# A change to a kernel

A Trainium2 kernel in raw Bass. Each change is traced through the code before it is run; then its result is given, and at the end why.

## The inputs

From the reference program:

~~~python
D_MODEL = 1024
BATCH = 1
SEQ = 256
DEPTH = 2
NORM_EPS = 1e-6
CONV_WIDTH = 4
DN_HEADS = 4
DN_HEAD_DIM = 128
DN_WIDTH = DN_HEADS * DN_HEAD_DIM
DN_CHUNK = 64
MB_HEADS = 4
MB_HEAD_DIM = 128
MB_WIDTH = MB_HEADS * MB_HEAD_DIM
MB_BLOCK = 256
MB_TOP_K = 3
MB_QUERY_BLOCK = 16
MB_SCALE = MB_HEAD_DIM ** -0.5
ROPE_THETA = 500000.0
ROPE_DIMS = MB_HEAD_DIM // 4
LRU_WIDTH = 512
LRU_GROUPS = 8
LRU_GROUP_DIM = LRU_WIDTH // LRU_GROUPS
LRU_C = 8.0
N_BRANCH = 3
FFN_HIDDEN = -(-8 * D_MODEL // (3 * 256)) * 256
IN_SPLIT_WIDTHS = (DN_WIDTH, DN_WIDTH, DN_WIDTH, DN_WIDTH, DN_HEADS, DN_HEADS,
                   MB_WIDTH, MB_WIDTH, MB_WIDTH, LRU_WIDTH, LRU_WIDTH, N_BRANCH * D_MODEL)
IN_COLS = sum(IN_SPLIT_WIDTHS)
kernel_name = 'hybrid_deltanet_moba_rglru_block'
~~~

The reference program's inputs, by name, type and shape:

~~~text
x: float32 [1, 256, 1024]
norm_mix: float32 [2, 1024]
w_in: float32 [2, 1024, 7688]
b_gate: float32 [2, 3072]
dn_conv: float32 [2, 4, 1536]
dn_a_log: float32 [2, 4]
dn_dt_bias: float32 [2, 4]
dn_norm: float32 [2, 128]
dn_out: float32 [2, 512, 1024]
mb_out: float32 [2, 512, 1024]
lru_conv_w: float32 [2, 4, 512]
lru_conv_b: float32 [2, 512]
lru_w_r: float32 [2, 8, 64, 64]
lru_b_r: float32 [2, 512]
lru_w_i: float32 [2, 8, 64, 64]
lru_b_i: float32 [2, 512]
lru_lambda: float32 [2, 512]
lru_out: float32 [2, 512, 1024]
w_o: float32 [2, 1024, 1024]
norm_ffn: float32 [2, 1024]
ffn_in: float32 [2, 1024, 5632]
ffn_down: float32 [2, 2816, 1024]
norm_final: float32 [1024]
~~~

## The kernel

This version passes the check below. Parts that the changes do not touch are left out, as marked.

~~~python
from contextlib import ExitStack
import numpy as np
import concourse.bass as bass
from concourse import mybir
F32 = mybir.dt.float32
F32R = mybir.dt.float32r
I32 = mybir.dt.int32
ALU = mybir.AluOpType
ACT = mybir.ActivationFunctionType
AX = mybir.AxisListType.X
P = 128
D = 1024
T = 256
L = 2
# ... lines 15 to 17 left out
TAPS = 4
EPS = 1e-6
FFN = 2816
KT = D // P
HALF = 1024
C_IN = 30
C_Y = 6
C_WO = 4
PAIRS = FFN // 256
C_FFN = 3 * PAIRS
CH = C_IN + C_Y + C_WO + C_FFN
NH = 2 * CH
FFN0 = C_IN + C_Y + C_WO
# ... lines 31 to 33 left out
MV0 = 26
CONVS, LX = (2, 3, 0, 1, 4, 5), (12, 13)
# ... lines 36 to 39 left out
TQ, TK, TV, TMQ, TMK, TMV, TLX, TLY, TZ, TG = 0, 4, 8, 12, 16, 20, 24, 28, 32, 36
NT = 60
OFF = {}
def _place(names):
    at = 0
    for name, n in names:
        OFF[name] = at
        at += n
    return at
NPAR = _place([("conv", 16 * TAPS), ("convb", 4), ("br", 4), ("bi", 4), ("lam", 4),
# ... lines 50 to 56 stand in the diff
NCON = _at
class Signal:
    def __init__(self, sem, name, known):
        self.sem, self.name = sem, name
        self.marks = known.get(name, {})
        self.n, self.new, self.layer = 0, {}, -1
    def up(self, step=None, layer=None):
        self.n += 1
        if step is not None:
            self.mark(step, layer)
        return self.sem, 1
    def mark(self, step, layer=None):
        self.new[self.layer if layer is None else layer, step] = self.n
    def at(self, layer, step):
# ... lines 71 to 77 stand in the diff
            return ctx.enter_context(nc.sbuf_tensor(name, shape, dt))
        def sem(name):
            return ctx.enter_context(nc.semaphore(name))
        raw = sb("raw", [P, RING, HALF])
        whi = sb("whi", [P, RING, HALF], F32R)
        wlo = sb("wlo", [P, RING, HALF], F32R)
        x = sb("x", [P, 2, D])
        ahi = sb("ahi", [P, KT, T], F32R)
        alo = sb("alo", [P, KT, T], F32R)
        proj = sb("proj", [P, NT, T])
# ... lines 88 to 96 stand in the diff
        Rm = sb("Rm", [P, 8, SUB])
        inv = sb("inv", [P, 8, P])
        attnT = sb("attnT", [P, 8, P])
        Vb = sb("Vb", [P, 8, HD])
        Kend = sb("Kend", [P, HEADS, HD])
        small = sb("small", [P, 308])
        wab = sb("wab", [P, KT, 16], F32R)
# ... lines 104 to 112 stand in the diff
        AC = Signal(sem("scalar_done"), "ac", known)
        PO = Signal(sem("gpsimd_done"), "po", known)
        signals = (PE, DV, AC, PO)
        block = ctx.enter_context(nc.Block())
        def c_(name, n=None, p=slice(0, P)):
            return con[p, CON[name]:CON[name] + n]
        def p_(name, i=0, n=1, p=slice(0, P)):
            return par[p, OFF[name] + i:OFF[name] + i + n]
        sm = {}
        at = 0
# ... lines 123 to 130 left out
        def tiles(t, n, p=slice(0, P)):
            return proj[p, t:t + n, :]
        def flat(ap):
            return ap.rearrange("p a b -> p (a b)")
# ... lines 135 to 140 left out
        def each(ap, n):
            return ap.unsqueeze(2).broadcast_to([ap.shape[0], ap.shape[1], n])
        ROT, AB, E1, NC, N01, CM, XM = 48, 44, 36, 40, 42, 44, 46
        SQJ, XS = 52, 36
        PR, PT, VTOK = 48, 54, 8
# ... lines 146 to 148 left out
        JUNK, FINAL, XW = 44, TZ, 8
        lower, upper = slice(0, 64), slice(64, 128)
        halves = ((0, lower), (1, upper))
        def b3(i, g):
            return bank[i][:, :].rearrange("p (g c) -> p g c", g=g)
# ... lines 154 to 164 left out
        TH, HID = 0, 4
# ... lines 166 to 178 left out
            return bank[FM.index(c) % 2]
        def in_copied(c):
            if c in CONVS:
                return DV, ("conv", CONVS.index(c))
# ... lines 183 to 190 stand in the diff
        def _(sp):
            def load(m):
# ... lines 193 to 203 stand in the diff
            sp.dma_start(con[:, :], consts).then_inc(loaded_con, 16)
            load(4)
            for l in range(L):
                if l:
                    sp.wait_ge(*AC.at(l - 1, ("in", 29)))
                    sp.wait_ge(*DV.at(l - 1, ("mixed", 3)))
                sp.dma_start(par[:, :], params[l]).then_inc(loaded_par, 16)
                for k in range(NH):
                    if l * NH + k + RING < NM:
                        load(l * NH + k + RING)
# ... lines 214 to 221 stand in the diff
        def _(pe):
            def products(dst, wcol, m, hi, lo, first, last):
                pe.matmul(dst, whi_of(m)[:, wcol], hi, start=first, stop=False, skip_group_check=True)
                pe.matmul(dst, whi_of(m)[:, wcol], lo, start=False, stop=False, skip_group_check=True)
                return pe.matmul(dst, wlo_of(m)[:, wcol], hi, start=False, stop=last, skip_group_check=True)
            def wait_split(l, k):
                pe.wait_ge(*DV.at("w", ("lo", l * NH + k)))
            def cols(j):
                return slice(j * P, (j + 1) * P)
            def by_output(l, k, dst, start_kt):
                for i in range(4):
                    kt = start_kt + i
# ... lines 234 to 237 left out
            def y_half(l, k, base):
                c = k // 2 - C_IN
                br = c % 3
                for i in range(2):
                    kt = (k % 2) * 2 + i
# ... lines 243 to 247 left out
            def by_tokens(l, k, hi, lo, first):
                m = l * NH + k
                for t in range(2):
                    tok = slice(t * P, (t + 1) * P)
# ... lines 252 to 257 left out
            def by_tokens_last(l, k, hi, lo, between):
                for t in range(2):
                    tok = slice(t * P, (t + 1) * P)
# ... lines 261 to 273 left out
            def gate_up_first(l, k, q, between):
                for t in range(2):
                    tok = slice(t * P, (t + 1) * P)
                    for h in range(2):
                        m = l * NH + k - 1 + h
                        for n in range(2):
                            kt, col = 2 * (q - 1 + h) + n, slice(n * 512, (n + 1) * 512)
                            pe.wait_ge(*DV.at(l, ("ffn", "lo", t, kt)))
# ... lines 282 to 295 left out
            def gate_up(l, k, j, q):
                m = l * NH + k
                for t in range(2):
                    tok = slice(t * P, (t + 1) * P)
# ... lines 300 to 302 left out
                    for n in range(2):
                        kt, col = 2 * q + n, slice(n * 512, (n + 1) * 512)
# ... lines 305 to 312 left out
                else:
                    PE.mark(("bulk", k))
            def turn_hidden(l, j):
                for t in range(2):
# ... lines 317 to 336 stand in the diff
                m, tok = l * NH + k, slice(t * P, (t + 1) * P)
                for n in range(2):
                    kt, col = 2 * q + n, slice(n * 512, (n + 1) * 512)
                    if k < 4:
                        pe.wait_ge(*DV.at(l, ("mix", "lo", t, kt)))
                    pe.matmul(dst, ahi[:, kt, tok], whi_of(m)[:, col], start=kt == 0, stop=False, skip_group_check=True)
                    pe.matmul(dst, ahi[:, kt, tok], wlo_of(m)[:, col], start=False, stop=False, skip_group_check=True)
                    ins = pe.matmul(dst, alo[:, kt, tok], whi_of(m)[:, col], start=False, stop=kt == KT - 1, skip_group_check=True)
# ... lines 345 to 366 left out
                if q < 3:
                    ins.then_inc(*PE.up(("bulk", k)))
                else:
                    PE.mark(("bulk", k))
# ... lines 371 to 391 stand in the diff
                    pe.wait_ge(*DV.at(l, "gcol"))
                    pe.wait_ge(*DV.at(l, ("zs", 1)))
                    for g in range(8):
                        ins = turn(4, g, sm["gcol"][:, g:g + 1].broadcast_to([P, P]))
# ... lines 396 to 408 left out
                if k == 15:
                    pe.wait_ge(*AC.at(l, "dif"))
                    for g in range(8):
                        h, m = divmod(g, 2)
                        tok = proj[:, TK + h, m * P:(m + 1) * P]
                        ins = exact(b3(4 + g // 4, 4)[:, g % 4, :], tok, tok)
                    ins.then_inc(*PE.up("kk"))
                if k == 21:
                    pe.wait_ge(*AC.at(l, "kend"))
                    for g in range(8):
                        h, m = divmod(g, 2)
# ... lines 420 to 426 stand in the diff
                        h, m = divmod(g, 2)
                        ins = turn(2, g, proj[:, TV + h, m * P:(m + 1) * P])
                    ins.then_inc(*PE.up("vT"))
# ... lines 430 to 453 left out
                if k == 31:
# ... lines 455 to 457 left out
                    for h in range(HEADS):
                        exact(b3(6, 4)[:, h, :], proj[:, TMQ + h, 0:P], proj[:, TMK + h, 0:P])
                        ins = exact(bank[2 + h // 2][:, (h % 2) * T:(h % 2 + 1) * T], proj[:, TMQ + h, P:T], proj[:, TMK + h, :])
                    ins.then_inc(*PE.up("scores"))
                if k == 35:
                    pe.wait_ge(*DV.at(l, "probs"))
# ... lines 464 to 470 stand in the diff
                    vt, pt = wide(VTOK, 4), wide(PT, 6)
                    for h in range(HEADS):
                        d0 = bank[2 + h // 2][:, (h % 2) * T:(h % 2) * T + P]
                        d1 = bank[2 + h // 2][:, (h % 2) * T + P:(h % 2 + 1) * T]
                        exact(d0, vt[:, h, :], pt[:, h, :])
                        exact(d1, vt[:, h, :], pt[:, 4 + 2 * h, :], True, False)
                        ins = exact(d1, vt[:, 4 + h, :], pt[:, 5 + 2 * h, :], False, True)
# ... lines 478 to 523 left out
                        for m in range(2):
                            ins = turn(6, 2 * h + m, wide(OZ, 4)[:, 4 * m + h, :])
                    ins.then_inc(*PE.up("oT"))
# ... lines 527 to 536 stand in the diff
                        if k == 0:
                            z_tokens(l)
                        side(l, k)
                        continue
                    wait_split(l, k)
                    if MV0 <= k < MV0 + 4:
# ... lines 543 to 598 left out
        def _(act):
            def hi(m):
                act.wait_ge(*landed(m))
                if m >= RING:
                    act.wait_ge(*PE.at((m - RING) // NH, ("bulk", (m - RING) % NH)))
                act.copy(whi_of(m), raw_of(m)).then_inc(*AC.up(("hi", m), "w"))
            def square(l, t, c):
                act.activation(flat(tiles(JUNK + 4 * t + 2 * c, 2)), x[:, t, c * 512:(c + 1) * 512], ACT.Square,
                               accum_out=sm["s4"][:, 2 * t + c:2 * t + c + 1]).then_inc(*AC.up(("sq4", t, c)))
            def x_round(l, step, nidx, t, kts):
# ... lines 609 to 624 stand in the diff
                hi(l * NH + AHEAD - 1 if l else 0)
                x_scaled(l, 0)
                x_round(l, "mix", 2 * l, 0, (0, 1))
                if l == 0:
                    hi(1)
                x_round(l, "mix", 2 * l, 0, (2, 3, 4, 5))
                if l == 0:
                    hi(2)
# ... lines 633 to 639 stand in the diff
                if l == 0:
                    hi(3)
                x_scaled(l, 1)
                x_round(l, "mix", 2 * l, 1, range(KT))
            def ffn_norm(l):
                for t in range(2):
                    x_round(l, "ffn", 2 * l + 1, t, range(KT))
                for t in range(2):
                    squares("ffn", t)
            def wab_hi(l):
                if l == 0:
                    act.wait_ge(loaded_ab, 16)
                act.copy(wab[:, :, 0:8], rab[:, l, :, :]).then_inc(*AC.up("wabh"))
# ... lines 653 to 655 left out
            def taps(l, k):
                if k in CONV_AT:
# ... lines 658 to 661 left out
                    for i in range(2):
                        act.activation(tmp[:, c % 2, i * T:(i + 1) * T], in_bank(CONVS[c])[:, i * T:(i + 1) * T], ACT.Copy,
                                       scale=p_("conv", TAPS * (2 * CONVS[c] + i) + 3)).then_inc(*AC.up(("tap", c)))
                if k in (AT[12] + 2, AT[13] + 2):
# ... lines 666 to 669 left out
                    for i in range(2):
                        t = 2 * (c - 12) + i
                        act.activation(proj[:, XC + t, :], in_bank(c)[:, i * T:(i + 1) * T], ACT.Identity, bias=p_("convb", t),
                                       scale=p_("conv", TAPS * (12 + t) + 3)).then_inc(*AC.up(("xtap", c - 12)))
            def side(l, k):
                if k == 0:
                    wab_hi(l)
                if k == 3:
                    act.wait_ge(loaded_par, l * 16 + 16)
                    act.activation(sm["anex"], p_("alog", 0, 4), ACT.Exp).then_inc(*AC.up("anex"))
                if k == 5:
                    act.wait_ge(*DV.at(l, "aabs"))
                    act.activation(sm["e"], sm["vabs"], ACT.Exp, scale=-1.0).then_inc(*AC.up())
                    act.activation(sm["bcol"], sm["bcol"], ACT.Tanh, scale=0.5).then_inc(*AC.up("aexp"))
                if k - 1 in CONV_AT:
                    c = CONV_AT.index(k - 1)
                    act.wait_ge(*DV.at(l, ("conv", c)))
                    act.activation(tmq[:, :], tmp[:, c % 2, :], ACT.Tanh, scale=0.5).then_inc(*AC.up(("tanh", c)))
                if k == 12:
                    act.wait_ge(*PE.at(l, "gbc"))
                    for g in range(8):
                        act.activation(wide(E1, 4)[:, g, :], b3(4 + g // 4, 4)[:, g % 4, :], ACT.Identity, bias=sm["gneg"][:, g:g + 1]).then_inc(*AC.up("dif"))
                    act.activation(sm["egc"], sm["gcol"], ACT.Exp).then_inc(*AC.up())
                if k == 13:
                    act.wait_ge(*PO.at(l, "causal"))
# ... lines 695 to 702 left out
                if k == 16:
                    act.wait_ge(*DV.at(l, "decay"))
                    for h in range(HEADS):
                        act.activation(Kend[:, h, :], b3(6 + h // 2, 4)[:, 2 * h % 4, :], ACT.Copy, scale=wide(E1, 4)[:, 2 * h, P - 1:P]).then_inc(*AC.up("kend"))
                if 20 <= k <= 29 and k % 2 == 0:
                    act.wait_ge(*PE.at(l, ("X", (k - 20) // 2)))
                    act.copy(mat(XM), b3(4, 8)).then_inc(*AC.up(("xcopy", (k - 20) // 2)))
                if k == 30:
                    act.wait_ge(*PE.at(l, "XN"))
                    act.copy(mat(XM)[upper, :, :], b3(4, 8)[upper, :, :]).then_inc(*AC.up("xn"))
# ... lines 713 to 719 stand in the diff
                        act.activation(Vb[:, g, :], b3(2 + g // 4, 4)[:, g % 4, :], ACT.Copy, scale=sm["vsc"][:, g:g + 1]).then_inc(*AC.up("vb"))
                if k in (AT[6] + 2, AT[7] + 2, AT[8] + 2, AT[9] + 2, AT[14] + 2, AT[15] + 2):
# ... lines 722 to 728 stand in the diff
                if k == 33:
                    act.wait_ge(*DV.at(l, "rowmax"))
                    pr = flat(tiles(PR, 6))
                    for g in range(8):
                        a, b = (g * P, g * P + P) if g < 4 else (512 + (g - 4) * T, 512 + (g - 3) * T)
                        act.activation(pr[:, a:b], pr[:, a:b], ACT.Exp, bias=sm["mx"][:, g:g + 1], scale=HD ** -0.5,
                                       accum_out=sm["rs"][:, g:g + 1]).then_inc(*AC.up())
                    AC.mark("exp")
                if k == 32:
                    act.wait_ge(*PE.at(l, ("vn", 0)))
                    act.copy(flat(tiles(VN0, 2)), bank[7][:, :]).then_inc(*AC.up(("vn", 0)))
                if k == 36:
                    act.wait_ge(*PE.at(l, "pT"))
                    for i in range(3):
                        act.copy(flat(tiles(PT + 2 * i, 2)), bank[(2, 3, 5)[i]][:, :]).then_inc(*AC.up("pcopy"))
                if k == 38:
                    act.wait_ge(*PE.at(l, "pv"))
                    for i in range(2):
                        act.copy(flat(bhi[:, 4 + 2 * i:6 + 2 * i, :]), bank[2 + i][:, :]).then_inc(*AC.up())
                    AC.mark("mbhi")
                if k == 4:
                    for t in range(2):
                        act.wait_ge(*PE.at(l, ("z", t)))
                        act.activation(flat(tiles(ZT + 2 * t, 2)), bank[4 + t][:, :], ACT.Tanh, scale=0.5).then_inc(*AC.up(("tz", t)))
                if k == 37:
                    act.wait_ge(*PE.at(l, ("vn", 1)))
                    act.copy(flat(tiles(VN1, 2)), bank[7][:, :]).then_inc(*AC.up(("vn", 1)))
                if k in (41, 43):
                    w, dst, bias = ("wi", TI, "bih") if k == 41 else ("wr", TR, "brh")
                    act.wait_ge(*PE.at(l, w))
                    for t in range(4):
                        act.activation(proj[:, dst + t, :], bank[2 + t // 2][:, (t % 2) * T:(t % 2 + 1) * T], ACT.Tanh,
                                       bias=sm[bias][:, t:t + 1], scale=0.5).then_inc(*AC.up())
# ... lines 762 to 770 left out
                if k == 44:
                    act.wait_ge(*AC.last())
                    for t in range(4):
                        act.activation(proj[:, A0 + t, :], proj[:, TR + t, :], ACT.Exp,
                                       bias=sm["sp4n"][:, t:t + 1], scale=sm["sp4n"][:, t:t + 1]).then_inc(*AC.up())
                if k == 45:
                    act.wait_ge(*AC.last())
                    for t in range(4):
                        act.activation(proj[:, TR + t, :], proj[:, TR + t, :], ACT.Tanh,
                                       bias=sm["sp2"][:, t:t + 1], scale=sm["sp2"][:, t:t + 1]).then_inc(*AC.up())
                    AC.mark("a0")
                if k == 43:
                    act.wait_ge(*PE.at(l, "oT"))
                    for i in range(2):
                        act.activation(flat(bhi[:, 2 * i:2 * i + 2, :]), bank[6 + i][:, :], ACT.Copy, scale=sm["nwh"]).then_inc(*AC.up(("dnhi", i)))
# ... lines 786 to 791 left out
                if k == 53:
                    act.wait_ge(*DV.at(l, "gelu_in"))
                    act.activation(tiles(TI, 4), tiles(TI, 4), ACT.Tanh, scale=float(np.sqrt(2 / np.pi))).then_inc(*AC.up("gelu_t"))
                if k == 56:
                    act.wait_ge(*DV.at(l, "lru_f"))
                    act.activation(bhi[:, 8:12, :], tiles(TI, 4), ACT.Copy, scale=0.25).then_inc(*AC.up("lruhi"))
                c = (k - 2) // 2
                if k % 2 == 0 and 18 <= c <= 29:
                    act.wait_ge(*PE.at(l, ("bulk", k - 1)))
                    for i in range(2):
                        t = 2 * c + i
                        act.activation(proj[:, t, :], in_bank(c)[:, i * T:(i + 1) * T], ACT.Tanh, bias=sm["bgh"][:, t - TG:t - TG + 1],
                                       scale=0.5).then_inc(*AC.up())
                    AC.mark(("in", c))
                if 66 <= k <= 72 and (k - 66) % 6 == 0:
                    for f in range(2):
                        i = 2 * ((k - 66) // 6) + f
                        act.wait_ge(*DV.at(l, ("mixf", i)))
                        act.activation(ahi[:, 2 * i:2 * i + 2, :], tiles(MIX + 2 * i, 2), ACT.Copy, scale=0.5).then_inc(*AC.up(("mixhi", i)))
                if k == 2 * FFN0:
                    ffn_norm(l)
                for j in range(PAIRS):
                    if k == 2 * FFN0 + ffn_done(j):
                        if j == 0:
                            act.wait_ge(*DV.at(l, "scales"))
                        for t in range(2):
                            act.wait_ge(*PE.at(l, ("gu", j, t)))
                            act.activation(proj[:, TH + 2 * (j % 2) + t, :], gu_bank(j, t)[:, 0:256], ACT.Tanh,
                                           scale=sm["hr"][:, t:t + 1]).then_inc(*AC.up(("ftanh", j, t)))
                    if k == 2 * FFN0 + ffn_turned(j):
                        act.wait_ge(*PE.at(l, ("hT", j)))
                        act.copy(flat(bhi[:, 2 * (j % 2):2 * (j % 2) + 2, :]), bank[3][:, :]).then_inc(*AC.up(("hidhi", j)))
            AC.layer = 0
            for l in range(L):
                AC.layer = l
                mix_norm(l)
                for k in range(NH):
                    if k == 2 * FFN0:
                        side(l, k)
                    taps(l, k)
                    if l * NH + k + AHEAD < NM and k != NH - 1:
                        hi(l * NH + k + AHEAD)
                    if k != 2 * FFN0:
# ... lines 835 to 847 stand in the diff
                ins.then_inc(*DV.up(name))
                return DV.n
            def settle(back=0):
                dv.wait_ge(*DV.last(back))
            def lo(m):
                dv.wait_ge(*AC.at("w", ("hi", m)))
# ... lines 854 to 868 left out
                step(dv.tensor_tensor(wab[:, :, 8:16], rab[:, l, :, :], wab[:, :, 0:8], ALU.subtract), "wab")
# ... lines 870 to 888 left out
            def conv(l, srcs, dsts, ws, done):
                for s in (1, 2, 3):
                    for i in range(2):
                        if s > 1:
                            settle(1)
                        step(dv.scalar_tensor_tensor(out=dsts[i][:, s:T], in0=srcs[i][:, 0:T - s], scalar=par[:, ws[i] + 3 - s:ws[i] + 4 - s],
                                                     in1=dsts[i][:, s:T], op0=ALU.mult, op1=ALU.add), done)
            def x_add(l, step_name, k, t, c):
                dv.wait_ge(*PE.at(l - 1 if step_name == "mix" else l, ("acc", k, t, c)))
                cols = slice(c * 512, (c + 1) * 512)
                step(dv.tensor_tensor(x[:, t, cols], bank[4 + 2 * t + c][:, :], x[:, t, cols], ALU.add), (step_name, "x", t, c))
            def x_split(l, name, nidx, t, kts):
# ... lines 901 to 932 stand in the diff
                        x_add(l, "mix", NH - 1, t, c)
                add(0, 0)
                add(0, 1)
                root(l, 0)
# ... lines 937 to 944 left out
                x_split(l, "mix", 2 * l, 0, (2, 3, 4, 5))
                if l == 0:
                    lo(2)
                x_split(l, "mix", 2 * l, 0, (6, 7))
                root(l, 1)
                x_scaled(l, 1)
# ... lines 951 to 976 stand in the diff
            def side(l, k):
                if k == 0:
                    wab_lo(l)
                if k == 5:
                    dv.wait_ge(loaded_par, l * 16 + 16)
                    step(dv.tensor_scalar(sm["v"][:, 0:4], p_("lam", 0, 4), -1.0, None, ALU.mult))
                    step(dv.tensor_scalar(sm["brh"], p_("br", 0, 4), 0.5, None, ALU.mult))
                    step(dv.tensor_scalar(sm["bih"], p_("bi", 0, 4), 0.5, None, ALU.mult))
                    step(dv.tensor_scalar(sm["bgh"], p_("bg", 0, 24), 0.5, None, ALU.mult))
# ... lines 986 to 1000 stand in the diff
                    step(dv.tensor_tensor(sm["vabs"], sm["v"], sm["s"], ALU.max), "aabs")
                if k == 7:
                    dv.wait_ge(*AC.at(l, "aexp"))
# ... lines 1004 to 1060 left out
                    step(dv.tensor_tensor(Rm[:, :, :], over(c_("eye", SUB), 8), Rm[:, :, :], ALU.subtract))
# ... lines 1062 to 1131 left out
                    step(dv.tensor_tensor(r, r, over(c_("cos", 256, slice(0, 32)), 4), ALU.mult))
# ... lines 1133 to 1135 left out
                    step(dv.tensor_tensor(s, s, over(c_("sin", 256, slice(0, 32)), 4), ALU.mult), ("cossin", k == 25))
# ... lines 1137 to 1140 left out
                if k == 32:
                    dv.wait_ge(*PE.at(l, "scores"))
                    pr = flat(tiles(PR, 6))
                    p0 = pr[:, 0:512].rearrange("p (h k) -> p h k", h=4)
                    step(dv.tensor_tensor(p0, b3(6, 4), over(c_("causal", 128), 4), ALU.add))
# ... lines 1146 to 1149 left out
                        step(dv.tensor_tensor(p1[:, :, P:T], s1[:, :, P:T], over(c_("causal", 128), 2), ALU.add), "masked")
                if k == 33:
                    pr = flat(tiles(PR, 6))
# ... lines 1153 to 1158 left out
                if k == 34:
# ... lines 1160 to 1162 left out
                    pr = flat(tiles(PR, 6))
# ... lines 1164 to 1241 left out
                for j in range(PAIRS):
                    if k == 2 * FFN0 + ffn_done(j):
                        for t in range(2):
# ... lines 1245 to 1248 left out
                            step(dv.scalar_tensor_tensor(out=proj[:, HID + 2 * (j % 2) + t, :], in0=th, scalar=sm["s2r"][:, t:t + 1],
                                                         in1=gu_bank(j, t)[:, 256:512], op0=ALU.mult, op1=ALU.mult), ("hid", j, t))
                    if k == 2 * FFN0 + ffn_turned(j):
                        b = slice(2 * (j % 2), 2 * (j % 2) + 2)
                        dv.wait_ge(*AC.at(l, ("hidhi", j)))
                        step(dv.tensor_tensor(flat(blo[:, b, :]), bank[3][:, :], flat(bhi[:, b, :]).bitcast(F32), ALU.subtract), ("hidden", j))
            HSM = UU
# ... lines 1256 to 1263 stand in the diff
                mix_update(l)
                for k in range(NH):
                    if k == 2 * FFN0 + 2:
                        rnorm(l, "ffn")
                        settle()
                        step(dv.tensor_scalar(sm["hr"], sm["nr"], 0.5, None, ALU.mult))
                        step(dv.scalar_tensor_tensor(out=sm["s2r"], in0=sm["nr"], scalar=0.5, in1=sm["nr"], op0=ALU.mult, op1=ALU.mult), "scales")
# ... lines 1271 to 1273 left out
                    for m in ((k - 1, k) if k == 2 * FFN0 else (k,)):
                        if l * NH + m + AHEAD < NM:
                            lo(l * NH + m + AHEAD)
            DV.layer = L
            last_update()
        @block.gpsimd
        def _(po):
            for l in range(L):
# ... lines 1282 to 1287 stand in the diff
def _constants():
    con = np.zeros((P, NCON), np.float32)
    def put(name, a):
# ... lines 1291 to 1297 stand in the diff
    cos, sin = np.cos(ang).astype(np.float32), np.sin(ang).astype(np.float32)
    put("cos", np.concatenate([cos, cos], 0))
    put("sin", np.concatenate([-sin, sin], 0))
    put("tri", (q[:, None] <= q[None, :]).astype(np.float32))
    i = np.arange(P)[:, None] % SUB
    j = np.arange(SUB)[None, :]
    put("eye", (i == j).astype(np.float32))
# ... lines 1305 to 1309 left out
def kernel(x, norm_mix, w_in, b_gate, dn_conv, dn_a_log, dn_dt_bias, dn_norm, dn_out, mb_out,
# ... lines 1311 to 1314 left out
    A = np.asarray
# ... lines 1316 to 1336 left out
    def put(name, a):
        par[:, :a.shape[1], OFF[name]:OFF[name] + a.shape[2]] = a
# ... lines 1339 to 1354 left out
                par[:, 64 * g:64 * g + 64, OFF[name] + P * t + 64 * g:OFF[name] + P * t + 64 * g + 64] = w[:, t, g]
    nm, nf = tiled(norm_mix, KT), tiled(norm_ffn, KT)
    norms = np.concatenate([w[l] for l in range(L) for w in (nm, nf)], 1)
    final = np.broadcast_to(A(norm_final)[None, :], (P, D))
# ... lines 1359 to 1366 stand in the diff
        nc = bacc.Bacc("TRN2", target_bir_lowering=False, num_devices=1)
        args = [nc.dram_tensor(n, a.shape, mybir.dt.from_np(a.dtype), kind="ExternalInput").ap() for n, a in arrays.items()]
        o = nc.dram_tensor("out_dram", (P, 2, D), F32, kind="ExternalOutput").ap()
        known = build(nc, *args, o, known)
    r = run_bass_kernel_spmd(nc, [arrays], core_ids=[0])
    y = np.asarray(r.results[0]["out_dram"])
    return np.ascontiguousarray(y.transpose(1, 0, 2)).reshape(1, T, D)
~~~

## The check

Each version is built for the chip and then run in the instruction-level simulator with its race detector on. The run must end, and the outputs must be finite and agree with the reference within bounds. A version can fail by a data race, a semaphore race, a deadlock, NaN or inf, wrong values, a read of memory that it has not written, or a refusal by the build. The simulator fills memory that was never written with NaN and refuses most reads of bytes that still belong to an earlier tile. The race detector takes semaphore waits and drains, with what follows from them, as order. Queue order serves between TensorE's matmuls and transposes, except in the row-tile case below; on another engine it does not order a compute instruction's write after an earlier compute instruction's read, whatever the distance. It also counts as data races, when nothing orders them, two engines on one PSUM bank and 32-partition quadrant, reads included; two matmuls from different row tiles of one tiling mode into one bank and quadrant; and two Pool instructions in which different Q7 cores both read or both write the same 16 partitions, the cores being counted from each operand's start partition. A wait on an engine's compute instruction covers its earlier compute instructions. Most reads of SBUF or PSUM bytes last written under another tensor's name are refused, padding included.

## Change 1, to the kernel above

~~~diff
--- before.py
+++ after.py
@@ -50,7 +50,7 @@
                ("dnorm", 1), ("bg", 24), ("alog", 4), ("dtb", 4), ("wr", 512), ("wi", 512)])
 CON = {}
 _at = 0
-for _n, _k in [("causal", 128), ("fold", 8), ("cos", 256), ("sin", 256), ("tri", 128), ("eye", 64),
+for _n, _k in [("causal", 128), ("cos", 256), ("sin", 256), ("tri", 128), ("eye", 64),
                ("up1", 64), ("up2", 64), ("up4", 64), ("up8", 64), ("up16", 64), ("up32", 64)]:
     CON[_n] = _at
     _at += _k
@@ -71,7 +71,7 @@
         return self.sem, self.marks.get((layer, step), 1)
     def last(self, back=0):
         return self.sem, self.n - back
-def build(nc, wstream, params, consts, norms, final, x_in, ident_in, ab_in, out, known):
+def build(nc, wstream, params, consts, final, x_in, unit_in, ab_in, out, known):
     ctx = ExitStack()
     with ctx:
         def sb(name, shape, dt=F32):
@@ -88,9 +88,9 @@
         bhi = sb("bhi", [P, 12, T], F32R)
         blo = sb("blo", [P, 12, T], F32R)
         con = sb("con", [P, NCON])
-        ident = sb("ident", [P, P])
+        unit = sb("unit", [P, P + 2 * L * KT])
+        ident, nrm = unit[:, 0:P], unit[:, P:P + 2 * L * KT]
         par = sb("par", [P, NPAR])
-        nrm = sb("nrm", [P, 2 * L * KT])
         tmp = sb("tmp", [P, 2, 2 * T])
         tmq = sb("tmq", [P, 2 * T])
         Tm = sb("Tm", [P, 8, SUB])
@@ -104,9 +104,9 @@
         rab = sb("rab", [P, L, KT, 8])
         bank = [ctx.enter_context(nc.psum_tensor(f"bank{i}", [P, 512], F32)) for i in range(8)]
         loaded_raw = [sem(f"loaded_raw{i}") for i in range(RING)]
-        loaded_x = [sem(f"loaded_x{i}") for i in range(2)]
-        loaded_final, loaded_ident = sem("loaded_final"), sem("loaded_ident")
-        loaded_con, loaded_nrm, loaded_par, loaded_ab = (sem(n) for n in ("loaded_con", "loaded_nrm", "loaded_par", "loaded_ab"))
+        loaded_x = [sem(f"loaded_x{i}") for i in range(3)]
+        loaded_final, loaded_unit = sem("loaded_final"), sem("loaded_unit")
+        loaded_con, loaded_par, loaded_ab = (sem(n) for n in ("loaded_con", "loaded_par", "loaded_ab"))
         stored = sem("stored")
         PE = Signal(sem("tensor_done"), "pe", known)
         DV = Signal(sem("vector_done"), "dv", known)
@@ -183,8 +183,8 @@
             if c in LX:
                 return DV, ("xc", LX.index(c))
             return AC, ("in", c)
-        def xt_of(kt):
-            return bank[kt // 2][:, (kt % 2) * T:(kt % 2 + 1) * T]
+        def xt_of(kt, t):
+            return bank[6 + kt // 4][:, (kt % 4) * P:(kt % 4 + 1) * P] if t else bank[kt // 2][:, (kt % 2) * P:(kt % 2 + 1) * P]
         def landed(m):
             return loaded_raw[m % RING], 16 * (m // RING + 1)
         @block.sync
@@ -193,11 +193,11 @@
                 if m >= RING:
                     sp.wait_ge(*DV.at("w", ("lo", m - RING)))
                 sp.dma_start(raw_of(m), wstream[m // 2, :, (m % 2) * HALF:(m % 2 + 1) * HALF]).then_inc(loaded_raw[m % RING], 16)
-            sp.dma_start(x[:, 0, :], x_in[:, 0, :]).then_inc(loaded_x[0], 16)
-            sp.dma_start(ident[:, :], ident_in).then_inc(loaded_ident, 16)
-            sp.dma_start(nrm[:, :], norms).then_inc(loaded_nrm, 16)
+            for c in range(2):
+                sp.dma_start(x[:, 0, c * 512:(c + 1) * 512], x_in[:, 0, c * 512:(c + 1) * 512]).then_inc(loaded_x[c], 16)
             load(0)
-            sp.dma_start(x[:, 1, :], x_in[:, 1, :]).then_inc(loaded_x[1], 16)
+            sp.dma_start(unit[:, :], unit_in).then_inc(loaded_unit, 16)
+            sp.dma_start(x[:, 1, :], x_in[:, 1, :]).then_inc(loaded_x[2], 16)
             for m in range(1, 4):
                 load(m)
             sp.dma_start(rab[:, :, :, :], ab_in).then_inc(loaded_ab, 16)
@@ -214,8 +214,11 @@
                     if l == L - 1 and k == 2 * FFN0:
                         sp.wait_ge(*DV.at(l, ("mixed", 3)))
                         sp.dma_start(flat(tiles(FINAL, 4)), final).then_inc(loaded_final, 16)
-            for t, c in ((0, 0), (1, 0), (1, 1), (0, 1)):
-                sp.wait_ge(*(DV.at(L, ("out", t)) if c else AC.at(L, ("out", t))))
+            for t, c in ((0, 0), (0, 1), (1, 1), (1, 0)):
+                if t and c:
+                    sp.wait_ge(*DV.at(L, "out"))
+                else:
+                    sp.wait_ge(*AC.at(L, ("out", t, c)))
                 sp.dma_start(out[:, t, c * 512:(c + 1) * 512], x[:, t, c * 512:(c + 1) * 512]).then_inc(stored, 16)
             sp.wait_ge(stored, 64)
         @block.tensor
@@ -317,20 +320,20 @@
                     pe.wait_ge(*DV.at(l, ("hid", j, t)))
                     for f in range(2):
                         ins = pe.transpose(bank[3][:, f * T + t * P:f * T + (t + 1) * P],
-                                           proj[:, HID + 2 * (j % 2) + t, f * P:(f + 1) * P], ident[:, :])
+                                           proj[:, HID + 2 * (j % 2) + t, f * P:(f + 1) * P], ident)
                 ins.then_inc(*PE.up(("hT", j)))
             def x_transpose(l, step, t):
                 for c in range(2):
                     if step == "ffn":
                         pe.wait_ge(*DV.at(l, ("ffn", "x", t, c)))
                     elif c == 0:
+                        pe.wait_ge(*DV.at(l, ("xs", t)))
+                    else:
                         pe.wait_ge(*AC.at(l, ("xs", t)))
-                    else:
-                        pe.wait_ge(*DV.at(l, ("xs", t)))
                     for kt in range(4 * c, 4 * c + 4):
                         col = slice(kt * P, (kt + 1) * P)
                         src = x[:, t, col] if step == "ffn" else flat(tiles(XS + 4 * t, 4))[:, col]
-                        ins = pe.transpose(xt_of(kt)[:, t * P:(t + 1) * P], src, ident[:, :])
+                        ins = pe.transpose(xt_of(kt, t), src, ident)
                         if kt % 2:
                             ins.then_inc(*PE.up((step, "xT", t, kt // 2)))
             def token_half(l, k, q, t, dst):
@@ -371,21 +374,19 @@
             def exact(dst, lhsT, rhs, start=True, stop=True):
                 return pe.matmul(dst, lhsT, rhs, start=start, stop=stop, skip_group_check=True)
             def turn(b, j, src):
-                return pe.transpose(b3(b + j // 4, 4)[:, j % 4, :], src, ident[:, :])
+                return pe.transpose(b3(b + j // 4, 4)[:, j % 4, :], src, ident)
             def side(l, k):
                 if k == 3:
                     pe.wait_ge(*DV.at(l, "wab"))
-                    for kt in range(KT):
-                        pe.matmul(bank[3][0:16, 0:T], wab[:, kt, :], ahi[:, kt, :], start=kt == 0, stop=False, skip_group_check=True)
-                        ins = pe.matmul(bank[3][0:8, 0:T], wab[:, kt, 0:8], alo[:, kt, :], start=False, stop=kt == KT - 1, skip_group_check=True)
+                    for t in range(2):
+                        tok = slice(t * P, (t + 1) * P)
+                        for kt in range(KT):
+                            pe.matmul(bank[3][:, 16 * t:16 * t + 16], ahi[:, kt, tok], wab[:, kt, :], start=kt == 0, stop=False, skip_group_check=True)
+                            ins = pe.matmul(bank[3][:, 16 * t:16 * t + 8], alo[:, kt, tok], wab[:, kt, 0:8], start=False, stop=kt == KT - 1,
+                                            skip_group_check=True)
                     ins.then_inc(*PE.up("ab"))
-                if k == 4:
+                if k == 10:
                     pe.wait_ge(loaded_con, 16)
-                    pe.wait_ge(*DV.at(l, "abrows"))
-                    for m in range(2):
-                        ins = exact(bank[3][:, T + 8 * m:T + 8 * m + 8], proj[0:16, AB, m * P:(m + 1) * P], c_("fold", 8, slice(0, 16)))
-                    ins.then_inc(*PE.up("abT"))
-                if k == 10:
                     pe.wait_ge(*DV.at(l, "grow"))
                     exact(bank[3][:, 0:8], c_("tri", P), sm["g"]).then_inc(*PE.up("gcum"))
                 if k == 11:
@@ -420,7 +421,7 @@
                         tok = slice(m * P, (m + 1) * P)
                         ins = exact(b3(6 + g // 4, 4)[:, g % 4, :], proj[:, TK + h, tok], proj[:, TQ + h, tok])
                     ins.then_inc(*PE.up("qk"))
-                if k == 28:
+                if k == 29:
                     pe.wait_ge(*AC.at(l, "ssq"))
                     pe.wait_ge(*DV.at(l, ("silu", 5)))
                     for g in range(8):
@@ -464,7 +465,7 @@
                     pe.wait_ge(*AC.at(l, "state"))
                     pr = flat(tiles(PR, 6))
                     for g in range(12):
-                        ins = pe.transpose(b3((2, 3, 5)[g // 4], 4)[:, g % 4, :], pr[:, g * P:(g + 1) * P], ident[:, :])
+                        ins = pe.transpose(b3((2, 3, 5)[g // 4], 4)[:, g % 4, :], pr[:, g * P:(g + 1) * P], ident)
                     ins.then_inc(*PE.up("pT"))
                 if k == 37:
                     pe.wait_ge(*AC.at(l, "pcopy"))
@@ -527,10 +528,15 @@
             pe.wait_ge(*DV.at(0, "zeros"))
             for i in range(6):
                 exact(bank[7][:, :], tmp[:, 0, 0:P], tmp[:, 0, :])
-            pe.wait_ge(loaded_ident, 16)
+            pe.wait_ge(loaded_unit, 16)
             for l in range(L):
                 PE.layer = l
+                if l:
+                    for i in range(6):
+                        exact(bank[3][:, 0:P], ident, ident)
                 x_transpose(l, "mix", 0)
+                for i in range(2):
+                    exact(bank[4][:, 0:P], ident, ident)
                 for k in range(NH):
                     c, half = divmod(k, 2)
                     if k < 4:
@@ -609,16 +615,16 @@
                 tok = slice(t * P, (t + 1) * P)
                 for kt in kts:
                     if kt % 2 == 0:
-                        act.wait_ge(*PE.at(l, (step, "xT", t, kt // 2)))
-                    act.activation(ahi[:, kt, tok], xt_of(kt)[:, tok], ACT.Copy,
+                        act.wait_ge(*PE.at(l, (step, "xT", t, kt // 4 * 2 + 1 if t else kt // 2)))
+                    act.activation(ahi[:, kt, tok], xt_of(kt, t), ACT.Copy,
                                    scale=nrm[:, nidx * KT + kt:nidx * KT + kt + 1]).then_inc(*AC.up((step, "hi", t, kt // 2)))
             def x_scaled(l, t):
                 act.wait_ge(*DV.at(l, ("mix", "nr", t)))
-                act.activation(flat(tiles(XS + 4 * t, 2)), x[:, t, 0:512], ACT.Copy, scale=sm["nr"][:, t:t + 1]).then_inc(*AC.up(("xs", t)))
+                act.activation(flat(tiles(XS + 4 * t + 2, 2)), x[:, t, 512:D], ACT.Copy, scale=sm["nr"][:, t:t + 1]).then_inc(*AC.up(("xs", t)))
             def mix_norm(l):
                 for c in range(2):
                     if l == 0:
-                        act.wait_ge(loaded_x[0], 16)
+                        act.wait_ge(loaded_x[c], 16)
                     else:
                         act.wait_ge(*DV.at(l, ("mix", "x", 0, c)))
                     square(l, 0, c)
@@ -633,7 +639,7 @@
                 x_round(l, "mix", 2 * l, 0, (6, 7))
                 for c in range(2):
                     if l == 0:
-                        act.wait_ge(loaded_x[1], 16)
+                        act.wait_ge(loaded_x[2], 16)
                     else:
                         act.wait_ge(*DV.at(l, ("mix", "x", 1, c)))
                     square(l, 1, c)
@@ -713,7 +719,7 @@
                 if k == 33:
                     act.wait_ge(*PE.at(l, "state"))
                     act.copy(flat(tiles(S1, 2)), bank[5][:, :]).then_inc(*AC.up("state"))
-                if k == 29:
+                if k == 30:
                     act.wait_ge(*PE.at(l, "vT"))
                     act.wait_ge(*DV.at(l, "vsc"))
                     for g in range(8):
@@ -722,7 +728,7 @@
                     c = CHUNK[k // 2 - 1]
                     act.wait_ge(*PE.at(l, ("bulk", k - 1)))
                     act.copy(flat(tiles(2 * c, 2)), in_bank(c)[:, :]).then_inc(*AC.up(("in", c)))
-                if k == MV0 + 4:
+                if k == MV0 + 5:
                     for t in range(2):
                         act.wait_ge(*PE.at(l, ("mv", t)))
                         act.copy(flat(tiles(VTOK + 2 * t, 2)), bank[6 + t][:, :]).then_inc(*AC.up(("mv", t)))
@@ -835,13 +841,20 @@
                         side(l, k)
             AC.layer = L
             for t in range(2):
-                for c in (range(2), (1, 0))[t]:
+                for c in range(2):
                     act.wait_ge(*DV.at(L, ("mix", "x", t, c)))
                     square(L, t, c)
-                act.wait_ge(*DV.at(L, ("mix", "nr", t)))
-                act.wait_ge(*DV.at(L, ("xw", t)))
-                act.activation(x[:, t, 0:512], flat(tiles(XW + 2 * t, 2)), ACT.Copy,
-                               scale=sm["nr"][:, t:t + 1]).then_inc(*AC.up(("out", t)))
+            def scaled_out(t, c):
+                act.activation(x[:, t, c * 512:(c + 1) * 512], flat(tiles(XW + 4 * t + 2 * c, 2)), ACT.Copy,
+                               scale=sm["nr"][:, t:t + 1]).then_inc(*AC.up(("out", t, c)))
+            act.wait_ge(*DV.at(L, ("mix", "nr", 0)))
+            act.wait_ge(*DV.at(L, "xw"))
+            scaled_out(0, 0)
+            act.wait_ge(*PO.at(L, ("xw", 0, 1)))
+            scaled_out(0, 1)
+            act.wait_ge(*DV.at(L, ("mix", "nr", 1)))
+            act.wait_ge(*PO.at(L, ("xw", 1, 0)))
+            scaled_out(1, 0)
         @block.vector
         def _(dv):
             def step(ins, name=None):
@@ -901,32 +914,41 @@
                 tok = slice(t * P, (t + 1) * P)
                 for kt in kts:
                     if kt % 2 == 0:
-                        dv.wait_ge(*AC.at(l, (name, "hi", t, kt // 2)))
-                    step(dv.scalar_tensor_tensor(out=alo[:, kt, tok], in0=xt_of(kt)[:, tok], scalar=nrm[:, nidx * KT + kt:nidx * KT + kt + 1],
+                        dv.wait_ge(*AC.at(l, (name, "hi", t, kt // 4 * 2 + 1 if t else kt // 2)))
+                    step(dv.scalar_tensor_tensor(out=alo[:, kt, tok], in0=xt_of(kt, t), scalar=nrm[:, nidx * KT + kt:nidx * KT + kt + 1],
                                                  in1=ahi[:, kt, tok].bitcast(F32), op0=ALU.mult, op1=ALU.subtract), (name, "lo", t, kt))
             def ffn_update(l):
-                for t in range(2):
-                    for c in range(2):
-                        x_add(l, "ffn", 2 * FFN0 - 1, t, c)
-                    x_split(l, "ffn", 2 * l + 1, t, range(KT))
-            def root(l, t, order=(0, 1)):
+                x_add(l, "ffn", 2 * FFN0 - 1, 0, 0)
+                x_add(l, "ffn", 2 * FFN0 - 1, 0, 1)
+                x_split(l, "ffn", 2 * l + 1, 0, (0, 1))
+                x_add(l, "ffn", 2 * FFN0 - 1, 1, 0)
+                x_add(l, "ffn", 2 * FFN0 - 1, 1, 1)
+                x_split(l, "ffn", 2 * l + 1, 0, range(2, KT))
+                x_split(l, "ffn", 2 * l + 1, 1, range(KT))
+            def root_first(l, t):
                 y, w, u = (sm[n][:, t:t + 1] for n in ("nr", "wn", "un"))
-                a, b = (sm["s4"][:, 2 * t + c:2 * t + c + 1] for c in order)
-                dv.wait_ge(*AC.at(l, ("sq4", t, order[0])))
+                a, b = (sm["s4"][:, 2 * t + c:2 * t + c + 1] for c in range(2))
+                dv.wait_ge(*AC.at(l, ("sq4", t, 0)))
                 step(dv.tensor_scalar(u, a, 1.0 / D, EPS, ALU.mult, ALU.add))
                 settle()
-                dv.wait_ge(*AC.at(l, ("sq4", t, order[1])))
+                dv.wait_ge(*AC.at(l, ("sq4", t, 1)))
                 step(dv.scalar_tensor_tensor(out=w, in0=b, scalar=1.0 / D, in1=u, op0=ALU.mult, op1=ALU.add))
                 settle()
                 step(dv.tensor_scalar(y.bitcast(I32), w.bitcast(I32), -0.5, float(0x5F3759DF), ALU.mult, ALU.add))
-                for three in (3.0, 12.0, 768.0):
-                    settle()
-                    step(dv.scalar_tensor_tensor(out=u, in0=y, scalar=w, in1=y, op0=ALU.mult, op1=ALU.mult))
-                    settle()
-                    step(dv.scalar_tensor_tensor(out=y, in0=u, scalar=-three, in1=y, op0=ALU.add, op1=ALU.mult), ("mix", "nr", t))
+                root_step(l, t, 3.0)
+            def root_step(l, t, three):
+                y, w, u = (sm[n][:, t:t + 1] for n in ("nr", "wn", "un"))
+                settle()
+                step(dv.scalar_tensor_tensor(out=u, in0=y, scalar=w, in1=y, op0=ALU.mult, op1=ALU.mult))
+                settle()
+                step(dv.scalar_tensor_tensor(out=y, in0=u, scalar=-three, in1=y, op0=ALU.add, op1=ALU.mult), ("mix", "nr", t))
+            def root(l, t):
+                root_first(l, t)
+                root_step(l, t, 12.0)
+                root_step(l, t, 768.0)
             def x_scaled(l, t):
                 settle()
-                step(dv.tensor_scalar(flat(tiles(XS + 4 * t + 2, 2)), x[:, t, 512:D], sm["nr"][:, t:t + 1], None, ALU.mult), ("xs", t))
+                step(dv.tensor_scalar(flat(tiles(XS + 4 * t, 2)), x[:, t, 0:512], sm["nr"][:, t:t + 1], None, ALU.mult), ("xs", t))
             def mix_update(l):
                 def add(t, c):
                     if l:
@@ -951,26 +973,21 @@
                 lo(l * NH + AHEAD - 1)
                 x_split(l, "mix", 2 * l, 1, range(KT))
             def last_update():
-                def weigh(t):
-                    step(dv.tensor_tensor(flat(tiles(XW + 2 * t, 2)), x[:, t, 0:512], flat(tiles(FINAL, 4))[:, 0:512], ALU.mult), ("xw", t))
-                def weighed(t):
-                    dv.wait_ge(*DV.at(L, ("mix", "nr", t)))
-                    step(dv.scalar_tensor_tensor(out=x[:, t, 512:D], in0=x[:, t, 512:D], scalar=sm["nr"][:, t:t + 1],
-                                                 in1=flat(tiles(FINAL, 4))[:, 512:D], op0=ALU.mult, op1=ALU.mult), ("out", t))
                 dv.wait_ge(loaded_final, 16)
                 step(dv.tensor_scalar(tiles(FINAL, 4), tiles(FINAL, 4), ROOT, None, ALU.mult), "final")
                 x_add(L, "mix", NH - 1, 0, 0)
                 x_add(L, "mix", NH - 1, 0, 1)
                 dv.wait_ge(*DV.at(L, ("mix", "x", 0, 0)))
-                weigh(0)
-                root(L, 0)
+                step(dv.tensor_tensor(flat(tiles(XW, 2)), x[:, 0, 0:512], flat(tiles(FINAL, 4))[:, 0:512], ALU.mult), "xw")
+                root_first(L, 0)
+                x_add(L, "mix", NH - 1, 1, 0)
                 x_add(L, "mix", NH - 1, 1, 1)
-                x_add(L, "mix", NH - 1, 1, 0)
+                root_step(L, 0, 12.0)
+                root_step(L, 0, 768.0)
+                root(L, 1)
                 settle()
-                weigh(1)
-                root(L, 1, (1, 0))
-                weighed(1)
-                weighed(0)
+                step(dv.scalar_tensor_tensor(out=x[:, 1, 512:D], in0=x[:, 1, 512:D], scalar=sm["nr"][:, 1:2],
+                                             in1=flat(tiles(FINAL, 4))[:, 512:D], op0=ALU.mult, op1=ALU.mult), "out")
             def rnorm(l, name):
                 dv.wait_ge(*AC.at(l, (name, "sq", 1)))
                 rsqrt(l, sm["ss"], sm["nr"], 2, 1.0 / D, EPS, (name, "nr"))
@@ -986,15 +1003,18 @@
                     step(dv.tensor_scalar(sm["nwh"], p_("dnorm"), 0.5, None, ALU.mult))
                     dv.wait_ge(*AC.at(l, "anex"))
                     step(dv.tensor_scalar(sm["anex"], sm["anex"], -1.0, None, ALU.mult))
-                if k == 4:
+                if k == 5:
                     dv.wait_ge(*PE.at(l, "ab"))
-                    step(dv.tensor_copy(proj[0:16, AB, :], bank[3][0:16, 0:T]), "abrows")
-                if k == 5:
-                    dv.wait_ge(*PE.at(l, "abT"))
-                    ab = bank[3][:, T:T + 16].rearrange("p (m j h) -> p j h m", m=2, j=2)
+                    ab = bank[3][:, 0:32].rearrange("p (m i j h) -> p i j h m", m=2, i=2, j=2)
                     az, bz = (a.rearrange("p (h m) -> p h m", m=2) for a in (sm["v"][:, 4:12], sm["bcol"]))
-                    step(dv.tensor_copy(bz, ab[:, 1]))
-                    step(dv.tensor_tensor(az, ab[:, 0], each(p_("dtb", 0, 4), 2), ALU.add))
+                    step(dv.tensor_copy(az, ab[:, 1, 0]))
+                    step(dv.tensor_copy(bz, ab[:, 1, 1]))
+                    settle(1)
+                    step(dv.tensor_tensor(az, ab[:, 0, 0], az, ALU.add))
+                    settle(1)
+                    step(dv.tensor_tensor(bz, ab[:, 0, 1], bz, ALU.add))
+                    settle(1)
+                    step(dv.tensor_tensor(az, az, each(p_("dtb", 0, 4), 2), ALU.add))
                     settle()
                     step(dv.tensor_scalar(sm["s"], sm["v"], -1.0, None, ALU.mult))
                     settle()
@@ -1256,8 +1276,8 @@
             DV.layer = 0
             step(dv.memset(tmp[:, 0, :], 0.0), "zeros")
             step(dv.memset(inv[upper, :, 0:SUB], 0.0))
-            dv.wait_ge(loaded_nrm, 16)
-            mixw = nrm[:, :].rearrange("p (l s k) -> p l s k", l=L, s=2)[:, :, 0, :]
+            dv.wait_ge(loaded_unit, 16)
+            mixw = nrm.rearrange("p (l s k) -> p l s k", l=L, s=2)[:, :, 0, :]
             step(dv.tensor_scalar(mixw, mixw, ROOT, None, ALU.mult), "norms")
             for l in range(L):
                 DV.layer = l
@@ -1282,6 +1302,12 @@
                 PO.layer = l
                 po.wait_ge(*AC.at(l, "dif"))
                 po.affine_select(wide(E1, 4), wide(E1, 4), [[0, 8], [1, P]], ALU.is_ge, -1e4, base=0, channel_multiplier=-1).then_inc(*PO.up("causal"))
+            PO.layer = L
+            po.wait_ge(*DV.at(L, "final"))
+            for t, c in ((0, 1), (1, 0)):
+                cols = slice(c * 512, (c + 1) * 512)
+                po.wait_ge(*DV.at(L, ("mix", "x", t, c)))
+                po.tensor_tensor(flat(tiles(XW + 4 * t + 2 * c, 2)), x[:, t, cols], flat(tiles(FINAL, 4))[:, cols], ALU.mult).then_inc(*PO.up(("xw", t, c)))
         return {s.name: s.new for s in signals}
 def _columns(w):
     return np.concatenate([w[:, :, 0:1536], w[:, :, 2056:4616], w[:, :, 1536:2048], w[:, :, 4616:]], axis=2)
@@ -1291,7 +1317,6 @@
         con[:a.shape[0], CON[name]:CON[name] + a.shape[1]] = a
     q = np.arange(P)
     put("causal", np.where(q[None, :] <= q[:, None], 0.0, -1e30).astype(np.float32))
-    put("fold", np.tile(np.eye(8, dtype=np.float32), (2, 1)))
     half = HD // 8
     inv = (np.float32(500000.0) ** (-np.arange(half, dtype=np.float32) / np.float32(half))).astype(np.float32)
     ang = (np.arange(T, dtype=np.float32)[None, :] * inv[:, None]).astype(np.float32)
@@ -1359,8 +1384,8 @@
     ab = win[:, :, 2048:2056].reshape(L, KT, P, 8).transpose(2, 0, 1, 3)
     xs = A(x).reshape(2, P, D).transpose(1, 0, 2)
     arrays = {"stream_dram": stream, "params_dram": par, "consts_dram": _constants(),
-              "norms_dram": np.ascontiguousarray(norms), "final_dram": np.ascontiguousarray(final),
-              "x_dram": np.ascontiguousarray(xs), "ident_dram": np.eye(P, dtype=np.float32),
+              "final_dram": np.ascontiguousarray(final),
+              "x_dram": np.ascontiguousarray(xs), "unit_dram": np.concatenate([np.eye(P, dtype=np.float32), norms], 1),
               "ab_dram": np.ascontiguousarray(ab)}
     known = {}
     for _ in range(3):
~~~

### Trace

1. Hunks in order.
- `CON` and `_constants` lose "fold"; `build` takes `unit_in`.
- `ident` and `nrm` become columns 0:128 and 128:160 of `unit`.
- Three `loaded_x` semaphores; `loaded_unit` replaces two.
- `xt_of(kt, t)`: banks 0-3 for t=0, banks 6-7 for t=1.
- SP: x token 0 loads in two halves; new store order and waits.
- PE: `xs` waits swapped; "ab" computed token-major in bank 3; the k==4 block removed; "vT" moves 28→29; filler matmuls into banks 3 and 4.
- ACT: new `x_round` waits, `x_scaled` half swapped, "vb" 29→30, "mv" copy 30→31, new tail.
- DVE: `x_split` waits, `ffn_update` reordered, `root` split, new `last_update`, new k==5 block.
- Pool: two `tensor_tensor` at the end.
- Host: `unit_dram` is eye beside norms.

2. Loads. The host order stream, params, consts, final, x, unit, ab matches the new signature. Each new DMA has its own semaphore, awaited at 16. ACT `square(0,0,c)` waits `loaded_x[c]` for the 512 columns it reads; token 1 waits `loaded_x[2]`. DVE `x_scaled` reads `x[:, t, 0:512]` after `root`, which waited ("sq4", t, 0) and ("sq4", t, 1). PE and DVE both wait `loaded_unit`. Does ACT see the scaled `nrm`? DVE's "norms" precedes ("xs", 0), PE waits on that at c=0, and ACT waits on "xT". The chain holds.

3. Scaled tiles, XS=52. For t=0 DVE writes tiles 52-53 (columns 0:512) and ACT writes 54-55. PE c=0 reads kt 0-3, columns 0:512, after the DVE mark; c=1 after the ACT mark. The waits follow the swap.

4. Bank sharing, t=0. kt 0,1 sit in bank 0 at columns 0:128 and 128:256; kt 6,7 in bank 3. "xT" index kt//2 fires on the odd kt, the bank's last write. The ("hi", 0, kt//2) mark is overwritten by the odd kt, so DVE enters a bank after ACT leaves it.

5. Bank sharing, t=1. kt 0-3 fill bank 6, kt 4-7 bank 7. The index `kt // 4 * 2 + 1` is 1 for kt 0 and 2, and 3 for kt 4 and 6. Mark 1 is set at kt=3 and mark 3 at kt=7, on PE and on ACT alike. The Trainium skill page "PSUM — Partial Sum Buffer" states that two engines on one bank and quadrant collide even when both only read; these waits give PE, ACT and DVE each bank in turn.

6. Are banks 6-7 free when the transposes arrive? `x_add` reads `bank[4 + 2*t + c]`, so banks 6 and 7 for t=1. FFN: c=0 waits ("ffn","x",1,0), the read of bank 6; c=1 waits ("ffn","x",1,1), the read of bank 7. Mix: ("xs",1) on DVE follows `root(l, 1)`, whose squares wait on ("mix","x",1,c). The FFN also writes through `gu_bank`, whose definition is left out. In the mix, the printed z banks are 4 and 5.

7. Fillers. `exact(bank[4][:, 0:P], ident, ident)` follows `x_transpose(l,"mix",0)`, which waited DVE ("xs",0), later than `add(0,0)`, the bank 4 read. Six fillers hit bank 3 at l=1; its last readers are ACT "hidhi" and DVE "hidden", and DVE's waits on ACT's. PE's wait on "hidden" before reading `blo` lies in omitted lines. Neither filler's result is read.

8. `ffn_update` order. DVE now needs ("acc",k,1,c) before ("lo",0,2..7). A cycle would need PE to issue the token-1 accumulation after a "lo" wait. `by_tokens_last` loops both tokens itself, and the printed FFN "lo" wait is in `gate_up_first`, which handles later halves. The first split needs only "xT" 0,0, which needs ("ffn","x",0,0). No cycle in the printed lines.

9. The "ab" product. Operands are float32r SBUF, output [128,16] and [128,8] fp32 in one bank. Columns 16t:16t+8 collect ahi·whi + alo·whi; columns 16t+8:16t+16 collect ahi·wlo. The t=1 `start` comes after the t=0 group has ended; the same PSUM page states the flag clears bits and leaves data. All 32 columns are written. The Trainium skill does not say whether float32r has a minimum moving width, so this point stays open. Side k==3 follows `z_tokens`, whose `token_half` waits each ("mix","lo",t,kt), covering `ahi`, `alo` and the bank 3 readers.

10. DVE k==5. `(m i j h)` is 2·2·2·4 = 32, with m token tile, i hi/lo, j a/b. With counts n+1 (copy az) and n+2 (copy bz): `settle(1)` waits n+1 before the az add (n+3), then n+2 before the bz add (n+4), then n+3 before the `dtb` add; `settle()` covers all. Each instruction has at most one PSUM input. The sum equals the old fold. `loaded_par` is awaited in the earlier k==5 block.

11. Waits lost with the k==4 blocks. `loaded_con` moves to k==10, ahead of `c_("tri")`. The printed DVE reads of `con`: "causal" follows "scores" at k=31; the waits before "eye", "cos" and "sin" are left out. PE's next bank 3 write at k==10 waits "grow", downstream of "aabs".

12. Moved steps. "vT" at k=29 reads tiles 8-11 (TV); the "mv" copy writes the same tiles (VTOK=8). ACT at k==30 executes `wait_ge(PE "vT")`, and the copy comes at k==31, so the write is ordered after the read. "vb" now follows "xn" on ACT; the PE waits at k==31 and around `Vb` are left out. All such waits go by mark name, so named ones move with the steps.

13. Tail, data. XW=8: DVE writes tiles 8-9, Pool 10-11 for (0,1) and 12-13 for (1,0); `scaled_out` reads XW+4t+2c = 8, 10, 12. FINAL is 32-35 and JUNK 44-51, disjoint. Pool operands are all SBUF, start at partition 0, so the same core serves the same partitions in both instructions. Pool waits "final" and each x mark it needs, which follows PE's "acc" of the same t and c and hence earlier users of tiles 10-13. DVE "xw" reads FINAL after waiting on its own ("mix","x",0,0), later than "final".

14. Tail, overwrites of x. `scaled_out(0,0)` overwrites bytes read by ACT's own square and DVE "xw": ("mix","nr",0) descends from a wait on ("sq4",0,1), and "xw" is awaited. (0,1) and (1,0) wait for the Pool reader; (1,0) also waits "nr" 1. DVE "out" follows the ("sq4",1,1) wait and `settle()`. The "nr" mark ends on the 768.0 step. Each store waits on its own writer; four stores give 64.

15. Tail, progress. DVE `root_first(L,0)` needs squares (0,c), then issues both token-1 adds, which ACT's next squares need. ACT waits "nr" 0 only afterwards, and those steps need nothing more from ACT. The chain completes.

16. Weighing. No printed line yields a fault. The riskiest new access is the token-1 transpose into banks 6-7, closed on entry by `pe.wait_ge(*DV.at(l, ("ffn", "x", t, c)))` and inside by the `kt // 4 * 2 + 1` waits. Open points rest on omitted lines: `gu_bank`'s banks and the "vb" consumers, each a possible race, and the narrow float32r matmul. The forecast is a pass.

Verdict before the run: it passes the check (chance of passing: 72 in 100).

### Result

The version passed the check. It also gave the right result on a Trainium2 chip.

## Why change 1 passed

A near version failed with a data race:

~~~text
PsumBankConflict: PSUM bank conflict (core 0): Activation READ(bank0) and the earlier PE WRITE(bank0) both use PSUM bank 0, partitions 0-31, and nothing orders them: the earlier instruction is PE instruction #10 and engine Activation is only synchronized with PE instructions through #8.
Prior Instruction I-666 :  PE Matmult out=[dt.float32@bank0_set+384:[[512, 128], [1, 128]]] in=[dt.float32@unit_set:[[160, 128], [1, 128]], dt.float32@proj_set+9600:[[15360, 128], [1, 128]]] start_tensor_calc=True stop_tensor_calc=True is_transpose=True tile_size=(128, 128) tile_position=(0, 0)  update:S[tensor_done]++1
[cut]
~~~

From that version to this one:

~~~diff
--- before.py
+++ after.py
@@ -185,5 +185,5 @@
             return AC, ("in", c)
         def xt_of(kt, t):
-            return bank[2 * t + kt // 4][:, (kt % 4) * P:(kt % 4 + 1) * P]
+            return bank[6 + kt // 4][:, (kt % 4) * P:(kt % 4 + 1) * P] if t else bank[kt // 2][:, (kt % 2) * P:(kt % 2 + 1) * P]
         def landed(m):
             return loaded_raw[m % RING], 16 * (m // RING + 1)
@@ -616,5 +616,5 @@
                 for kt in kts:
                     if kt % 2 == 0:
-                        act.wait_ge(*PE.at(l, (step, "xT", t, kt // 2)))
+                        act.wait_ge(*PE.at(l, (step, "xT", t, kt // 4 * 2 + 1 if t else kt // 2)))
                     act.activation(ahi[:, kt, tok], xt_of(kt, t), ACT.Copy,
                                    scale=nrm[:, nidx * KT + kt:nidx * KT + kt + 1]).then_inc(*AC.up((step, "hi", t, kt // 2)))
@@ -915,5 +915,5 @@
                 for kt in kts:
                     if kt % 2 == 0:
-                        dv.wait_ge(*AC.at(l, (name, "hi", t, kt // 2)))
+                        dv.wait_ge(*AC.at(l, (name, "hi", t, kt // 4 * 2 + 1 if t else kt // 2)))
                     step(dv.scalar_tensor_tensor(out=alo[:, kt, tok], in0=xt_of(kt, t), scalar=nrm[:, nidx * KT + kt:nidx * KT + kt + 1],
                                                  in1=ahi[:, kt, tok].bitcast(F32), op0=ALU.mult, op1=ALU.subtract), (name, "lo", t, kt))
~~~

The weakest place is the PSUM layout of the x transposes against the waits of their readers. The deciding rule is in the Trainium skill, "PSUM — Partial Sum Buffer": two engines must not use one bank and quadrant at once, even on disjoint columns. The message applies the same rule.

The near version put four transposes in each bank, `bank[2 * t + kt // 4]`, but waited on mark `kt // 2`. At t=0, kt=0, ACT waits only for the kt=1 transpose, while PE still writes kt 2 and 3 into bank 0. I-666 is the kt=3 transpose: its output offset is 384 = 3·128, and its source offset is 9600 = 36·256 + 384, column 384 of the tiles that start at `XS` = 36. Counting six warm-up matmuls first, kt=1 is PE #8 and kt=3 is #10, as reported. The ACT read is likely an `x_round` copy.

The passing version makes every wait name the last write of its bank. For t=0, `bank[kt // 2]` holds two transposes, so mark `kt // 2` covers the whole bank; this line removes the reported conflict. For t=1, banks 6 and 7 hold four each, and `kt // 4 * 2 + 1` selects the marks set at kt=3 and kt=7, for ACT behind PE and for DVE behind ACT. Token 1 with the shorter waits, and the near version on a chip: not run.

The trace in hindsight. Steps 4 and 5 decided it: each wait was matched to its bank's last write. Step 3 is false in "XS=52" and "tiles 52-53 … 54-55": `SQJ, XS = 52, 36` gives XS=36, so DVE writes tiles 36-37 and ACT 38-39. The offset 9600 confirms it; the wait argument is unaffected.

Steps 6 (`gu_bank`), 7 (the "hidden" wait), 8 (`between` in `by_tokens_last`), 9 (the body of `z_tokens`), 11 ("grow") and 12 (the `Vb` readers) rested on left-out lines. The pass settles those race and deadlock doubts for the checker. The build and the chip run settle the narrow float32r matmul for these shapes.

To carry over. When a change repacks matmul or transpose outputs into PSUM banks, list for each bank its last TensorE write and check that every reader's waits cover that write (by naming it or a later TensorE compute instruction, or through another engine that waited for it), and that a second reading engine waits for the first one's last read of the bank.
